# A change to a kernel

A Trainium2 kernel in raw Bass. Each change is traced through the code before it is run; then its result is given, and at the end why.

## The inputs

From the reference program:

~~~python
D_MODEL = 1024
BATCH = 1
SEQ = 256
DEPTH = 1
N_META = 16
GDN_HEADS = 8
GDN_DK = 128
GDN_DV = 128
CONV_WIDTH = 4
CHUNK = 64
ATT_HEADS = 8
ATT_KV_HEADS = 2
ATT_HD = 128
ATT_GROUP = ATT_HEADS // ATT_KV_HEADS
IDX_HEADS = 8
IDX_HD = 64
TOPK_MAX = 256
Q_BLOCK = 128
ROPE_THETA = 10000.0
D_FF = 4 * D_MODEL
EPS = 1e-6
GDN_QK_W = GDN_HEADS * GDN_DK
GDN_V_W = GDN_HEADS * GDN_DV
ATT_Q_W = ATT_HEADS * ATT_HD
ATT_KV_W = ATT_KV_HEADS * ATT_HD
SPLITS = (GDN_QK_W, GDN_QK_W, GDN_V_W, GDN_V_W, GDN_HEADS, GDN_HEADS,
          ATT_Q_W, ATT_KV_W, ATT_KV_W, IDX_HEADS * IDX_HD, IDX_HD, IDX_HEADS,
          D_MODEL, D_MODEL)
N_IN = sum(SPLITS)
DEPTH_2 = 2
HEAD_DIM = 64
MIX_HEADS = 12
MIX_WIDTH = MIX_HEADS * HEAD_DIM
MEM_HEADS = 4
MEM_WIDTH = MEM_HEADS * HEAD_DIM
MEM_LEN = 256
CONV_WIDTH_2 = 3
ROPE_DIM = HEAD_DIM // 4
ROPE_THETA_2 = 500000.0
MOBA_BLOCK = 256
MOBA_TOPK = 3
MOBA_Q_CHUNK = 16
D_FF_2 = 2816
N_EXPERTS = 8
TOP_K = 2
LN_EPS = 1e-5
def setup_inputs(seed=0):
    out = dict(first_inputs(seed))
    for name, value in second_inputs(seed + 1).items():
        if name != "x":
            out[name + "_2"] = value
    return out
def setup_inputs(seed=0):
    import zlib
    import numpy as np
    out = dict(_drawn_inputs(seed))
    spreads = {}
    factors = {'post_mlp_norm': 2.806}
    for name, (base, spread) in spreads.items():
        noise = np.random.default_rng([zlib.crc32(name.encode()), seed]).standard_normal(out[name].shape)
        drawn = base * np.exp(spread * noise) if base else spread * noise
        out[name] = jnp.asarray(drawn.astype(out[name].dtype))
    for name, factor in factors.items():
        out[name] = (out[name] * factor).astype(out[name].dtype)
    return out
~~~

## The kernel

This version passes the check below. Parts that the changes do not touch are left out, as marked.

~~~python
from contextlib import ExitStack
import numpy as np
import concourse.bass as bass
from concourse import mybir
F32 = mybir.dt.float32
F32R = mybir.dt.float32r
I32 = mybir.dt.int32
U32 = mybir.dt.uint32
ALU = mybir.AluOpType
ACT = mybir.ActivationFunctionType
AX = mybir.AxisListType.X
P = 128
NM = 16
SEQ = 256
# ... lines 15 to 84 left out
        self.now, self.passed, self.cast, self.last, self.tallied = None, {}, {}, None, None
    def stage(self, name):
        self.now = f"{self.name}_{name}"
    def did(self, *events):
        n = self.counts.total[self.now] = self.counts.total.get(self.now, 0) + 1
        self.last = (self.now, n)
        for ev in events:
            self.counts.value[ev] = (self.now, n)
        return self.sem(self.now), 1
# ... lines 94 to 100 left out
    def wait_ge(self, *events):
        for ev in events:
            name, n = self.counts.value.get(ev, (None, 0)) if isinstance(self.e, Idle) else self.counts.value[ev]
            if n > self.passed.get(name, 0):
                self.passed[name] = n
                self.e.wait_ge(self.sem(name), n)
    def wait_all(self, name):
        self.wait_ge(*[("end", name, other) for other in ("pe", "dve", "act", "pool")])
class Banks:
# ... lines 110 to 113 left out
        self.turn, self.held, self.at, self.kept = 0, {}, {}, []
    def take(self, q, *key, keep=False):
        b = self.turn
        while b in self.kept:
            b = (b + 1) % len(self.banks)
        if keep:
            self.kept.append(b)
        self.turn = (b + 1) % len(self.banks)
        if b in self.held:
            q.wait_ge(*self.read.get(self.held[b], {}))
        self.held[b] = key
        self.at[key] = b
        return self.banks[b]
    def __call__(self, *key):
        return self.banks[self.at[key]]
    def full(self, *key):
        self.kept.remove(self.at[key])
    def drop(self, key, *events):
        for ev in events:
            self.read.setdefault(key, {})[ev] = True
# ... lines 134 to 138 left out
        self.tag, self.blocks, self.at, self.slot, self.before = tag, [], {}, [], []
    def add(self, name, parts, shape):
        self.at[name] = len(self.blocks)
        self.blocks.append((parts, shape))
# ... lines 143 to 149 left out
def program(nc, A, cst, out):
    off, ncst = layout()
    ctx = ExitStack()
    with ctx:
# ... lines 154 to 165 left out
        C = sb("consts", [P, ncst])
# ... lines 167 to 173 left out
        plays, banks = emit(A, cst, out, sem, counts, off, arena, arena_r, ring, ring_r, hi_ring, C, vec, sm, posi, ix, flag, bank)
# ... lines 175 to 183 left out
        def _(e):
            pe(e)
        @block.vector
        def _(e):
            dve(e)
        @block.scalar
        def _(e):
            act(e)
        @block.gpsimd
        def _(e):
            pool(e)
        @block.sync
        def _(e):
            sp(e)
def emit(A, cst, out, sem, counts, off, arena, arena_r, ring, ring_r, hi_ring, C, vec, sm, posi, ix, flag, bank):
    def cc(name, a=0, b=None):
        o, n = off[name]
        return C[:, o + a:o + (n if b is None else b)]
# ... lines 202 to 207 left out
    def at(o, *dims, of=arena):
        n = int(np.prod(dims))
        assert o + n <= ARN, o + n
        return shaped(of[:, o:o + n], dims)
# ... lines 212 to 216 left out
    def bc(ap, n):
        return ap.unsqueeze(1).to_broadcast([P, n, P])
# ... lines 219 to 224 left out
    B = Banks([b[:, :] for b in bank])
    nX = Pair(*[shaped(ring_r[:, NRAW * BLK + 8 * T * j:NRAW * BLK + 8 * T * (j + 1)], (8, T)) for j in range(2)])
    X = Pair(nX.hi[:, :, 0:SEQ], nX.lo[:, :, 0:SEQ])
    ident, ones = cc("ident"), cc("ones")
    def source(w, k0, nk, c0, gw):
        return w[k0 * P:(k0 + nk) * P, c0:c0 + gw].rearrange("(k p) n -> p k n", p=P)
    def whole(v):
        return v
    W, WO = Weights("w"), Weights("o")
    win = A["w_in"][0]
    def weigh(name, w, c0, ncols):
        for g in range(ncols // 256):
            W.add((name, g), [(whole, source(w, 0, 8, c0 + 256 * g, 256))], (8, 256))
    def weigh_rows(name, w, KT):
        for hf in range(2):
# ... lines 240 to 254 left out
    W.blocks[0] = ([(lambda v, h=h: v[:, 4 * h:4 * h + 4, :], source(win, 4 * h, 4, C_IN["gk"], 256)) for h in range(2)], (8, 256))
# ... lines 256 to 260 left out
    for name in ("aq", "gate_a", "gate_b"):
        weigh(name, win, C_IN[name], 1024)
    weigh("wa", A["w_branch_gdn"][0], 0, 1024)
    weigh("wb", A["w_branch_dsa"][0], 0, 1024)
    weigh_rows("wo", A["w_out"][0], 8)
    for layer in range(2):
        weigh(("mk", layer), A["w_mem_kv_2"][layer], 0, 256)
        weigh(("mv", layer), A["w_mem_kv_2"][layer], 256, 256)
    weigh("mlp_up", A["w_up"][0], 0, 4096)
    weigh_rows("mlp_dn", A["w_down"][0], 32)
    weigh("uc", A["w_in_a_2"][0], 768, 768)
    weigh("uh", A["w_in_a_2"][0], 1536, 768)
    weigh(("qm", 0), A["w_in_a_2"][0], 2304, 256)
    weigh("ub", A["w_in_a_2"][0], 0, 768)
    weigh_rows(("o", 0), A["w_o_2"][0], 8)
    for j in range(11):
# ... lines 277 to 286 stand in the diff
    weigh_experts(WO)
    W.place(first_expert, NRAW, [NRAW, NRAW + 1] + [(first_expert + j) % NRAW for j in range(NRAW)])
    WO.place(0, NRAW, list(range(NBIG)))
# ... lines 290 to 293 left out
    def sp_blocks(q, of):
        for i, (parts, (k, n)) in enumerate(of.blocks):
            a = of.slot[i] * BLK
            slot = shaped(ring[:, a:a + k * n], (k, n))
            if of.before[i] is not None:
                q.wait_ge(("used", of.tag, of.before[i]))
# ... lines 300 to 309 left out
    def act_high(q, upto, of=None):
        of = of or W
        for i in range(q.cast.get(of.tag, 0), min(upto, len(of.blocks) - 1) + 1):
            m = int(np.prod(of.blocks[i][1]))
            a, b = of.slot[i] * BLK, (i % NHI) * BLK
            q.wait_ge(("in", of.tag, i))
            if i >= NHI:
                q.wait_ge(("used", of.tag, i - NHI))
            q.e.copy(hi_ring[:, b:b + m], ring[:, a:a + m]).then_inc(*q.did(("hi", of.tag, i)))
            q.cast[of.tag] = i + 1
    POOL_LOW = [W.at["aq", r] for r in range(1, 4)]
    def dve_low(q, upto, of=None):
        of = of or W
        for i in range(q.cast.get(of.tag, 0), min(upto, len(of.blocks) - 1) + 1):
            m = int(np.prod(of.blocks[i][1]))
            a, b = of.slot[i] * BLK, (i % NHI) * BLK
            q.cast[of.tag] = i + 1
            if of is W and i in POOL_LOW:
                continue
            q.wait_ge(("hi", of.tag, i))
            q.e.tensor_tensor(ring_r[:, a:a + m], ring[:, a:a + m], hi_ring[:, b:b + m].bitcast(F32), ALU.subtract).then_inc(*q.did(("lo", of.tag, i)))
# ... lines 331 to 336 left out
        q.e.matmul(ps, a[0], b[0], start=first, stop=False)
        q.e.matmul(ps, a[0], b[1], start=False, stop=False)
        return q.e.matmul(ps, a[1], b[0], start=False, stop=last)
    def pe_tiles(q, name, g, tile, x, x0, n, ready, j0=None):
# ... lines 341 to 343 left out
        for m in range(many):
# ... lines 345 to 347 left out
            for k in range(8):
                q.wait_ge(*ready(k))
                t = mm3(q, ps[:, 0:n], (w.hi[:, k, m * P:(m + 1) * P], w.lo[:, k, m * P:(m + 1) * P]),
                        (x.hi[:, k, x0:x0 + n], x.lo[:, k, x0:x0 + n]), k == 0, k == 7)
            t.then_inc(*q.did(("ps", tile, j), *([("used", W.tag, i)] if m == many - 1 else [])))
            yield j
    def pe_linear(q, name, g, tile, x, x0, n, ready, after=None):
        for j in pe_tiles(q, name, g, tile, x, x0, n, ready):
            if after is not None:
                after(j)
    def pe_opening(q, parts, x, x0, n, ready):
# ... lines 359 to 364 left out
                tiles.append((B.take(q, tile, 2 * g + m), w, m, [("ps", tile, 2 * g + m)] + ([("used", W.tag, i)] if m else [])))
        for k in range(8):
            q.wait_ge(*ready(k))
            for ps, w, m, ends in tiles:
                t = mm3(q, ps[:, 0:n], (w.hi[:, k, m * P:(m + 1) * P], w.lo[:, k, m * P:(m + 1) * P]),
                        (x.hi[:, k, x0:x0 + n], x.lo[:, k, x0:x0 + n]), k == 0, k == 7)
                if k == 7:
                    t.then_inc(*q.did(*ends))
    def pe_tokens(q, name, g, tile, x, ready, c):
        i = W.at[name, g]
        w = halves(i, W)
        q.wait_ge(("lo", W.tag, i))
        ps = B.take(q, tile, 2 * g + c)
        for k in range(8):
            q.wait_ge(*ready(k))
            t = mm3(q, ps[:, 0:256], (x.hi[:, k, c * P:(c + 1) * P], x.lo[:, k, c * P:(c + 1) * P]), (w.hi[:, k, :], w.lo[:, k, :]), k == 0, k == 7)
        t.then_inc(*q.did(("ps", tile, 2 * g + c), *([("used", W.tag, i)] if c else [])))
# ... lines 382 to 400 left out
    for key, n in VECTORS:
# ... lines 402 to 442 left out
    gains, qt = at(21304, 2, 1024), [at(20000 + SEQ * j, SEQ) for j in range(4)]
# ... lines 444 to 448 left out
    cos2, sin2 = C[:, later + 520:later + 776], C[:, later + 776:later + 1032]
    mix2 = pair_at(6656, 8, SEQ)
    kx, vx = at(10752, 6, SEQ), at(12288, 2, 12 * 65)
    memT, memin = Pair(at(4224, 8, SEQ, of=arena_r), at(20736, 8, SEQ, of=arena_r)), at(2176, 2, 1024)
    ang, kf = at(20480, SEQ), at(20736, SEQ)
    qm = at(13856, 2, SEQ)
# ... lines 455 to 461 stand in the diff
    lg, m8b, gt2, oh = at(8192, 2, 8), at(8208, 2, 8), at(8224, 2, 8), at(8240, 2, 2, 8)
    ixf, sel, ge, posm, cnt = at(8272, 2, 8), at(8288, 2, 8), at(8304, 2, 8), at(8320, 2, 8), at(8336, 8)
    lgT = at(8344, SEQ)
# ... lines 465 to 473 left out
    vx4 = vx.rearrange("p a (h d) -> p a h d", d=65)
    alpha = float(4 ** 0.25)
    def sp_first(q):
        q.e.dma_start(C[:, 0:2 * P], cst[:, 0:2 * P]).then_inc(*q.landed("in_ident", ("in", "ident")))
        q.e.dma_start(min_, A["meta_tokens"]).then_inc(*q.landed("in_meta", ("in", "meta")))
        for a in range(2):
            q.e.dma_start(xin[:, a, :], A["x"][0, a * P:(a + 1) * P, :]).then_inc(*q.landed(f"in_x{a}", ("in", "x", a)))
        q.e.dma_start(rows[0:nvec, 0, :], A["vectors"][0:nvec, :]).then_inc(*q.landed("in_vec"))
        q.e.dma_start(rows[0:96, 1, :], A["vectors"][nvec:nvec + 96, :]).then_inc(*q.landed("in_vec", ("in", "vec")))
        q.e.dma_start(wsm, A["gate_weights"].rearrange("p (k n) -> p k n", n=24)).then_inc(*q.landed("in_small", ("in", "small")))
    def sp_smalls(q):
        q.e.dma_start(dtb, A["dt_bias"].to_broadcast([P, 8])).then_inc(*q.landed("in_gate"))
        q.e.dma_start(alog, A["a_log"].to_broadcast([P, 8])).then_inc(*q.landed("in_gate", ("in", "gate")))
        q.e.dma_start(posi[:, :], A["positions_2"].to_broadcast([P, SEQ])).then_inc(*q.landed("in_pos", ("in", "pos")))
        q.e.dma_start(wr, A["w_router_2"][0].rearrange("(k p) n -> p k n", p=P)).then_inc(*q.landed("in_router", ("in", "router")))
# ... lines 489 to 499 left out
        ps = B.take(q, "stir", name)
        for _ in range(n):
            q.e.matmul(ps[:, 0:P], ident, ident, start=True, stop=True).then_inc(*q.did())
    def pe_load(q):
        q.wait_ge(("in", "ident"))
        pe_stir(q, 0, 10)
        for j, n in ((0, nvec), (1, 96)):
            q.wait_ge(("in", "vec"))
            ps = B.take(q, "rows", j)
            q.e.transpose(ps[:, 0:n], rows[0:n, j, :], cc("ident")[0:n, 0:n]).then_inc(*q.did(("ps", "rows", j)))
# ... lines 510 to 514 left out
        for k in range(8):
            q.wait_ge(("lo", "half", k // 4), ("x", "n", k))
            for m in range(2):
                t = mm3(q, tiles[m][:, 0:T], (w.hi[:, k, m * P:(m + 1) * P], w.lo[:, k, m * P:(m + 1) * P]), (nX.hi[:, k, :], nX.lo[:, k, :]), k == 0, k == 7)
                if k == 7:
                    t.then_inc(*q.did(("ps", "gk", m), *([("used", W.tag, 0)] if m else [])))
            if k < 2:
                pe_turn_token(q, k + 6)
        ps = B.take(q, "small", 0)
# ... lines 524 to 589 left out
    def pe_gate_rows(q):
        for c, t0, n in ((0, 16, P), (1, 16 + P, P), (2, 0, NM)):
            q.wait_ge(("smallT",))
            ps = B.take(q, "g3", c)
            q.e.transpose(ps[0:n, 0:24], smallT[0:24, t0:t0 + n], cc("ident")[0:24, 0:24]).then_inc(*q.did(("ps", "g3", c)))
    def pe_gate_meta(q):
        q.wait_ge(("gmb",), ("in", "const"))
        ps = B.take(q, "rep")
        q.e.matmul(ps[:, 0:16], cc("Rep")[0:NM, :], gmb[0:NM, :], start=True, stop=True).then_inc(*q.did(("ps", "rep")))
    def pe_gate_sums(q):
        q.wait_ge(("gG",), ("gB",))
        ps = B.take(q, "cum")
# ... lines 602 to 604 left out
        q.e.matmul(ps[:, 33:34], cc("OB"), gG[:, 16:17], start=True, stop=True).then_inc(*q.did(("ps", "cum")))
# ... lines 606 to 634 left out
            q.e.tensor_tensor(aT[0:n, 8 * c:8 * c + 8], ps[0:n, 8:16], dtb[0:n, :], ALU.add).then_inc(*q.did(("at", c)))
# ... lines 636 to 653 left out
    def dve_gate_meta(q):
        q.wait_ge(("ps", "rep"), ("in", "const"))
        q.e.tensor_tensor(hm[:, 0:8], B("rep")[:, 0:8], cc("hmask"), ALU.mult).then_inc(*q.did())
        q.e.tensor_tensor(hm[:, 8:16], B("rep")[:, 8:16], cc("hmask"), ALU.mult).then_inc(*q.did(("hm",)))
        B.drop(("rep",), ("hm",))
        q.wait_ge(("hm",))
        q.e.tensor_reduce(gG[:, 16:17], hm[:, 0:8], AX, ALU.add).then_inc(*q.did(("gG",)))
        q.e.tensor_reduce(gB[:, 16:17], hm[:, 8:16], AX, ALU.add).then_inc(*q.did(("gB",)))
# ... lines 662 to 689 left out
        ps = B.take(q, "decay", g[0])
# ... lines 691 to 694 left out
        ps, gl = B("decay", g[0]), slice(g[0], g[-1] + 1)
# ... lines 696 to 702 left out
        ps = B("decay", g[0])
# ... lines 704 to 709 left out
    def pool_decays(q, g):
# ... lines 711 to 713 left out
        q.e.tensor_tensor(AT[:, gl, :], dec[:, gl, :], bc(msk[1], len(g)), ALU.mult).then_inc(*q.did(("AT0", g[0])))
# ... lines 715 to 718 left out
        ps = B.take(q, "beta", g[0])
# ... lines 720 to 727 left out
    def act_channels(q, name, i):
        dst, w0, c0 = chan[name]
# ... lines 730 to 735 left out
    def act_silu(q, name, j):
        dst, _, c0 = chan[name]
        q.wait_ge(("conv", c0 + j))
        q.e.activation(dst[:, j, :], dst[:, j, :], ACT.Silu).then_inc(*q.did(("silu", name, j)))
    def dve_channels(q, name, i):
        dst, w0, c0 = chan[name]
# ... lines 742 to 786 left out
        ps = B.take(q, "kT", g[0])
# ... lines 788 to 790 left out
        ps = B.take(q, "kk", g[0])
# ... lines 792 to 809 left out
        ps = B.take(q, "vT", g[0])
# ... lines 811 to 820 left out
        ps = B.take(q, "qk", g[0])
# ... lines 822 to 827 left out
            q.e.scalar_tensor_tensor(out=dec[:, m, :], in0=B("qk", g[0])[:, x * P:(x + 1) * P], scalar=rk[:, m:m + 1], in1=dec[:, m, :], op0=ALU.mult, op1=ALU.mult).then_inc(*q.did(("att", g[0])))
# ... lines 829 to 987 left out
    def dve_substitute(q, i):
        n, c0 = 16 - i, i // 2
# ... lines 990 to 1009 left out
        ps = B.take(q, "D0", g[0])
# ... lines 1011 to 1022 left out
        ps = B.take(q, "my", b)
# ... lines 1024 to 1030 left out
        ps = B.take(q, "mDT", b)
# ... lines 1032 to 1056 left out
        ps = B.take(q, "vn16")
# ... lines 1058 to 1111 left out
        ps = B.take(q, "y", i)
# ... lines 1113 to 1118 left out
        ps = B.take(q, "DT", i)
# ... lines 1120 to 1287 left out
        ps = B.take(q, "osum")
# ... lines 1289 to 1320 left out
    def pe_rope(q, tile, d, rot, *events):
        n = d.shape[-1]
        ps = B.take(q, "rope", *tile)
        q.wait_ge(*events)
        q.e.matmul(ps[:, 0:n], rot, d, start=True, stop=True).then_inc(*q.did(("ps", "rope", *tile)))
    def pool_rope(q, tile, d, cosn):
        q.wait_ge(("ps", "rope", *tile))
        q.e.tensor_tensor(d, d, cosn, ALU.mult).then_inc(*q.did(("rcos", *tile)))
    def dve_rope_sin(q, tile, d, sinn, tmps, c, free):
        n = d.shape[-1]
        q.wait_ge(("ps", "rope", *tile), *free)
# ... lines 1332 to 1336 left out
        q.e.tensor_tensor(d, d, tmps[c % 3][:, 0:n], ALU.add).then_inc(*q.did(("roped", *tile)))
# ... lines 1338 to 1341 left out
                dve_rope_sin(q, tile, d, sinn, tmps, c, [("roped", *items[a - 3 + c][0])] if a else [])
# ... lines 1343 to 1345 left out
        for c, (k0, n) in enumerate(((0, NM), (NM, P), (NM + P, P))):
# ... lines 1347 to 1396 left out
        for c, (k0, n) in enumerate(((0, NM), (NM, P), (NM + P, P))):
# ... lines 1398 to 1411 left out
        nk = NM + P * (qt + 1)
# ... lines 1413 to 1428 left out
        q.e.tensor_tensor(scores[:, nk - P:nk], scores[:, nk - P:nk], cc("CB", P, 2 * P), ALU.add).then_inc(*q.did(("taken", qt, -1)))
# ... lines 1430 to 1437 left out
        for qt in range(2):
# ... lines 1439 to 1442 left out
            q.e.tensor_tensor(mb[:, qt, nk - P:nk], mb[:, qt, nk - P:nk], cc("CB", P, 2 * P), ALU.add).then_inc(*q.did(("mb", qt)))
# ... lines 1444 to 1476 left out
    class Heads:
# ... lines 1478 to 1489 left out
        def get(self, i):
            u, qt = self.items[i]
            return self.units[u], qt, self.units[u]["nk"](qt)
        def seen(self, i):
            return [(j, a, n) for j, (a, n) in enumerate(self.segs) if a < self.get(i)[2]]
    def pe_attention(q, H, filler=iter(())):
        nm, N = H.name, len(H.items)
        for i in range(N + 5):
            if i < N:
# ... lines 1499 to 1501 left out
                q.e.matmul(ps[:, 0:nk], u["q"][:, qt * P:(qt + 1) * P], u["k"][:, 0:nk], start=True, stop=True).then_inc(*q.did(("ps", nm, "qk", i)))
# ... lines 1503 to 1519 left out
        for _ in filler:
            pass
    def act_attention(q, H, filler=iter(())):
        nm, N = H.name, len(H.items)
        for i in range(N + 5):
            if i < N:
# ... lines 1526 to 1528 left out
                q.wait_ge(("top", nm, i))
                if i >= 4:
                    q.wait_ge(("ps", nm, "pt", i - 4))
                q.e.activation(pb[:, 0:nk], src, ACT.Exp, bias=s[:, 0:1], accum_out=s[:, 1:2]).then_inc(*q.did(("exp", nm, i)))
                if u["bias"] is None:
                    B.drop((nm, "qk", i), ("exp", nm, i))
            if 0 <= i - 3 < N:
# ... lines 1536 to 1542 left out
                full = [j for j, a, n in use if n == P]
# ... lines 1544 to 1551 left out
        for _ in filler:
            pass
    def dve_attention(q, H, filler=iter(())):
        nm, N = H.name, len(H.items)
        for i in range(N + 6):
# ... lines 1557 to 1561 left out
            if i < N:
                u, qt, nk = H.get(i)
                s, src = H.st[i % 4], B(nm, "qk", i)[:, 0:nk]
                q.wait_ge(("ps", nm, "qk", i))
                if u["bias"] is not None:
                    if i >= 3:
                        q.wait_ge(("exp", nm, i - 3))
# ... lines 1569 to 1572 left out
                q.e.tensor_reduce(s[:, 0:1], src, AX, ALU.max, negate=True).then_inc(*q.did(("top", nm, i)))
            if 0 <= i - 1 < N:
                s, pb, nk = H.st[(i - 1) % 4], H.Pb[(i - 1) % 4], H.get(i - 1)[2]
                q.wait_ge(("exp", nm, i - 1))
# ... lines 1577 to 1581 left out
        for _ in filler:
# ... lines 1583 to 1652 left out
    def sp_x_again(q):
        q.wait_all("dsa")
        q.e.dma_start(xin2, A["x"][0].rearrange("(a p) d -> p a d", p=P)).then_inc(*q.landed("in_x2", ("in", "x2")))
        sp_gain(q, "wo", "post_mix_norm", mix_gain)
    def act_keep(q, name, j, dst):
        q.wait_ge(("ps", name, j))
        q.e.copy(dst[:, j, :], B(name, j)[:, 0:SEQ]).then_inc(*q.did((name, j)))
        B.drop((name, j), (name, j))
    def dve_keep(q, name, j, dst):
        q.wait_ge(("ps", name, j))
        q.e.tensor_copy(dst[:, j, :], B(name, j)[:, 0:SEQ]).then_inc(*q.did((name, j)))
        B.drop((name, j), (name, j))
    def sp_memory(q):
        q.wait_ge(("ps", "wa", 7))
        q.e.dma_start(memin, A["mem_2"][0].rearrange("(a p) d -> p a d", p=P)).then_inc(*q.landed("in_mem", ("in", "mem")))
# ... lines 1668 to 1682 left out
    def act_memory(q, layer):
        act_keep(q, ("mk", layer), 0, kms[layer])
        act_keep(q, ("mk", layer), 1, kms[layer])
# ... lines 1686 to 1690 left out
    def row_blocks(name, KT):
        return [(hf, k0, min(4, KT - k0)) for hf in range(2) for k0 in range(0, KT, 4)]
    def row_banks(hf, c):
        return [(hf, c, p) for p in range(2)] if hf and c else [(hf, c)]
    def row_key(tile, r, c):
        hf = r // 2
        return (tile, hf, c, r % 2) if hf and c else (tile, hf, c)
# ... lines 1698 to 1730 stand in the diff
        two = [B.take(q, "turned", ln, k) for k in range(0, 8, 2)]
        for c in range(2):
            for hf in range(2):
                q.wait_ge(("z", ln, c, hf))
# ... lines 1735 to 1741 left out
    def act_weighed(q, ln, bufs, ks):
        for k in ks:
            act_split(q, X.hi[:, k, :], bufs[k % 4], ("q", ln, k), ("xhi", ln, k))
    def dve_weighed(q, ln, bufs, ks, gain, offset=None):
# ... lines 1746 to 1771 left out
    def dve_row_sum(q, name, c, sums, root):
        q.e.tensor_reduce(root[:, c:c + 1], sums[:, c, :], AX, ALU.add).then_inc(*q.did(("rowsum", name, c)))
# ... lines 1774 to 1781 left out
        for hf in range(2):
            part = slice(512 * hf, 512 * hf + 512)
            q.e.scalar_tensor_tensor(out=xr[:, c, part], in0=src[:, c, part], scalar=root[:, c:c + 1], in1=more[:, c, part], op0=ALU.mult, op1=ALU.add).then_inc(*q.did((*event, c, hf)))
    def sp_gain(q, name, key, dst):
        r = vrows[key]
        q.e.dma_start(dst, A["vectors"][r:r + 8, :].rearrange("a (o b) -> o (a b)", o=1).to_broadcast([P, 1024])).then_inc(*q.landed("in_gain", ("in", "gain", name)))
    def pe_mix(q):
        for hf in pe_rows(q, "wo", 8, "wo", mg, lambda k: [("mg", k)]):
# ... lines 1790 to 1799 left out
        for hf, k0, nk in row_blocks("wo", 8):
# ... lines 1801 to 1828 left out
        for hf, k0, nk in row_blocks("wo", 8):
# ... lines 1830 to 1882 left out
        for hf, k0, nk in row_blocks("mlp_dn", 32):
# ... lines 1884 to 1899 left out
    def dve_mlp(q):
# ... lines 1901 to 1908 left out
        for hf, k0, nk in row_blocks("mlp_dn", 32):
# ... lines 1910 to 1912 left out
            if (hf, k0) == (1, 12):
# ... lines 1914 to 1916 left out
                q.e.tensor_scalar(cos2, kf, -2.0, 1.0, ALU.mult, ALU.add).then_inc(*q.did(("cos2",)))
# ... lines 1918 to 1929 left out
    def dve_angles(q):
# ... lines 1931 to 1937 left out
        q.e.tensor_scalar(ang, ang, cc("inv2"), None, ALU.mult).then_inc(*step())
        for big in (4096.0, 1.0):
            rest, parts = two_pi * big, []
# ... lines 1941 to 1969 left out
        q.wait_ge(("ps", tile, r, c), *free)
# ... lines 1971 to 1980 left out
        for hf in range(2):
# ... lines 1982 to 1999 left out
    def sp_gains(q, ln, names, li, *free):
        q.wait_ge(*free)
        for y, key in enumerate(names):
            r = vrows[key] + 8 * li
            q.e.dma_start(gains[:, y, :], A["vectors"][r:r + 8, :].rearrange("a (o b) -> o (a b)", o=1).to_broadcast([P, 1024])).then_inc(*q.landed("in_gains", ("in", "gains", ln)))
    class Pairs:
        def __init__(self, name, units, o):
            self.name, self.units = name, units
            self.items = [(u, qt, par) for u in range(len(units)) for qt in range(2) for par in range(2)]
            self.prob = [at(o + 512 * j, 512) for j in range(3)]
            self.turn = [at(o + 1536 + 512 * j, 512) for j in range(3)]
            self.rows = [at(o + 3072 + 256 * j, 2, P) for j in range(2)]
            self.top = [at(o + 3584 + 2 * j, 2) for j in range(4)]
            self.share = [at(o + 3592 + 2 * j, 2, 1) for j in range(2)]
        def get(self, i):
            u, qt, par = self.items[i]
            return self.units[u], qt, par, 1 if self.units[u]["causal"] and qt == 0 else 2
    def pe_pairs(q, H):
        nm, N = H.name, len(H.items)
        for i in range(N + 6):
            if i < N and i % 2 == 0:
                u, qt, par, nj = H.get(i)
                both = [B.take(q, nm, "qk", i + y) for y in range(2)]
                for e in range(2):
                    q.wait_ge(*u["t"](e))
                    for y in range(2):
                        rows = slice(64 * y, 64 * y + 64)
                        t = q.e.matmul(both[y][:, e * nj * P:(e + 1) * nj * P], u["q"][rows, e, qt * P:(qt + 1) * P], u["k"][rows, e, 0:nj * P], start=True, stop=True)
                        if e:
                            t.then_inc(*q.did(("ps", nm, "qk", i + y)))
            if 0 <= i - 2 < N:
                nj = H.get(i - 2)[3]
                pb = H.prob[(i - 2) % 3]
                ps = B.take(q, nm, "pt", i - 2)
                q.wait_ge(("exp", nm, i - 2))
                for x in range(2 * nj):
                    t = q.e.transpose(ps[:, x * P:(x + 1) * P], pb[:, x * P:(x + 1) * P], ident)
                t.then_inc(*q.did(("ps", nm, "pt", i - 2)))
            if 0 <= i - 3 < N:
                u, qt, par, nj = H.get(i - 3)
                pt = H.turn[(i - 3) % 3]
                ps = B.take(q, nm, "o", i - 3)
                q.wait_ge(("pt", nm, i - 3), *u["tv"])
                for e in range(2):
                    for j in range(nj):
                        x = e * nj + j
                        t = q.e.matmul(ps[:, 65 * e:65 * e + 65], pt[:, x * P:(x + 1) * P], u["v"](j, 2 * e + par), start=(j == 0), stop=(j == nj - 1))
                t.then_inc(*q.did(("ps", nm, "o", i - 3)))
            if 0 <= i - 5 < N and (i - 5) % 2:
                n = (i - 5) // 2
                ps = B.take(q, nm, "ot", n)
                q.wait_ge(("rows", nm, i - 5), ("rows", nm, i - 6))
                for e in range(2):
                    t = q.e.transpose(ps[:, e * P:(e + 1) * P], H.rows[n % 2][:, e, :], ident)
                t.then_inc(*q.did(("ps", nm, "ot", n)))
            yield
    def act_pairs(q, H):
        nm, N = H.name, len(H.items)
        for i in range(N + 6):
            if i < N:
                nj = H.get(i)[3]
                ps, pb = B(nm, "qk", i), H.prob[i % 3]
                q.wait_ge(("top", nm, i))
                if i >= 3:
                    q.wait_ge(("ps", nm, "pt", i - 3))
                for e in range(2):
                    part = slice(e * nj * P, (e + 1) * nj * P)
                    q.e.activation(pb[:, part], ps[:, part], ACT.Exp, bias=H.top[i % 4][:, e:e + 1]).then_inc(*q.did(("exp", nm, i)))
                B.drop((nm, "qk", i), ("exp", nm, i))
            if 0 <= i - 2 < N:
                n = 2 * H.get(i - 2)[3] * P
                q.wait_ge(("ps", nm, "pt", i - 2))
                if i - 2 >= 3:
                    q.wait_ge(("ps", nm, "o", i - 5))
                q.e.copy(H.turn[(i - 2) % 3][:, 0:n], B(nm, "pt", i - 2)[:, 0:n]).then_inc(*q.did(("pt", nm, i - 2)))
                B.drop((nm, "pt", i - 2), ("pt", nm, i - 2))
            if 0 <= i - 5 < N and (i - 5) % 2:
                u, qt = H.get(i - 5)[0:2]
                n, k = (i - 5) // 2, u["k2"]
                act_split(q, mix2.hi[:, k:k + 2, qt * P:(qt + 1) * P], B(nm, "ot", n)[:, 0:SEQ].rearrange("p (e t) -> p e t", e=2), ("ps", nm, "ot", n), ("ohi", nm, n))
            yield
    def dve_pairs(q, H):
        nm, N = H.name, len(H.items)
        for i in range(N + 6):
            if i < N:
                u, qt, par, nj = H.get(i)
                ps = B(nm, "qk", i)[:, 0:2 * nj * P].rearrange("p (e k) -> p e k", e=2)
                q.wait_ge(("ps", nm, "qk", i))
                if u["causal"]:
                    last = ps[:, :, (nj - 1) * P:nj * P]
                    q.e.tensor_tensor(last, last, bc(cc("CB", P, 2 * P), 2), ALU.add).then_inc(*q.did(("masked", nm, i)))
                    q.wait_ge(("masked", nm, i))
                if i >= 4:
                    q.wait_ge(("exp", nm, i - 4))
                q.e.tensor_reduce(H.top[i % 4], ps, AX, ALU.max, negate=True).then_inc(*q.did(("top", nm, i)))
            if 0 <= i - 4 < N:
                par = H.get(i - 4)[2]
                n = (i - 4) // 2
                ps = B(nm, "o", i - 4)[:, 0:130].rearrange("p (e d) -> p e d", e=2)
                rs = H.share[i % 2]
                q.wait_ge(("ps", nm, "o", i - 4))
                q.e.reciprocal(rs, ps[:, :, 64:65]).then_inc(*q.did(("share", nm, i - 4)))
                q.wait_ge(("share", nm, i - 4))
                if n >= 2:
                    q.wait_ge(("ps", nm, "ot", n - 2))
                q.e.tensor_tensor(H.rows[n % 2][:, :, 64 * par:64 * par + 64], ps[:, :, 0:64], rs.to_broadcast([P, 2, 64]), ALU.mult).then_inc(*q.did(("rows", nm, i - 4)))
                B.drop((nm, "o", i - 4), ("rows", nm, i - 4))
            if 0 <= i - 5 < N and (i - 5) % 2:
                u, qt = H.get(i - 5)[0:2]
                n, k, part = (i - 5) // 2, u["k2"], slice(qt * P, (qt + 1) * P)
                dve_split(q, mix2.hi[:, k:k + 2, part], mix2.lo[:, k:k + 2, part], B(nm, "ot", n)[:, 0:SEQ].rearrange("p (e t) -> p e t", e=2), ("ohi", nm, n), ("mix2", nm, k, qt))
                B.drop((nm, "ot", n), ("mix2", nm, k, qt))
            yield
    def advance(pairs, n):
        for _ in range(n):
            next(pairs, None)
    def finish(pairs):
        for _ in pairs:
            pass
    def paired(nm, k):
        return [("mix2", nm, k - k % 2, qt) for qt in range(2)]
    def memory_pairs(layer):
        return [dict(q=qm, k=kms[layer], v=lambda j, h: vms[layer][:, j, h, :], causal=False, k2=6,
                     t=lambda e: [("raw", ("qm", layer), e), (("mk", layer), e)], tv=[("mv", layer, 0), ("mv", layer, 1), ("mv1",)])]
# ... lines 2124 to 2126 left out
    def pe_layer0(q):
# ... lines 2128 to 2132 left out
        pairs = pe_pairs(q, mem0)
# ... lines 2134 to 2138 left out
    def act_scaled(q, name, j, dst):
        act_raw(q, name, j, dst[:, j, :], 0.125)
    def act_layer0(q):
# ... lines 2142 to 2151 left out
        pairs = act_pairs(q, mem0)
# ... lines 2153 to 2157 left out
        for hf, k0, nk in row_blocks(("o", 0), 8):
# ... lines 2159 to 2162 left out
    def dve_layer0(q):
# ... lines 2164 to 2180 left out
        pairs = dve_pairs(q, mem0)
# ... lines 2182 to 2191 left out
        for hf, k0, nk in row_blocks(("o", 0), 8):
# ... lines 2193 to 2223 left out
        for hf, k0, nk in row_blocks("dd", 22):
# ... lines 2225 to 2228 left out
    def dve_dense(q):
        rest = dve_both_weighed(q, "a0")
        for j in range(11):
# ... lines 2232 to 2239 left out
            if j >= 2:
                next(rest, None)
        dve_split(q, gg.hi[:, 21, :], gg.lo[:, 21, :], gtmp[21 % 4], ("gghi", 21), ("gg", 21))
        for hf, k0, nk in row_blocks("dd", 22):
            dve_low(q, W.at["dd", hf, k0] + 2)
            if k0 == 20:
                dve_rows_summed(q, "dd", hf, "b0", lambda c: [("y", "a0", c)])
        dve_weighed(q, "b0", qt, range(8), vrows["ln2_g_2"], vrows["ln2_b_2"])
        q.mark("dense")
    def pool_dense(q):
# ... lines 2250 to 2299 stand in the diff
        for k in range(8):
            q.wait_ge(("ps", "turned", "a1", k - k % 2))
            q.e.activation(yT[:, k, :], turned_part("a1", k), ACT.Identity, bias=vcol("ln1_b_2", 8 + k), scale=vcol("ln1_g_2", 8 + k)).then_inc(*q.did(("yT", "a1", k)))
            B.drop(("turned", "a1", k - k % 2), ("yT", "a1", k))
        q.mark("layer1")
    def dve_rope_two(q, items, tmps, r):
        q.wait_ge(("sin2",))
        for c in range(2):
            tile, d = items[2 * r + c]
# ... lines 2309 to 2341 stand in the diff
                dve_rows_summed(q, "o1", hf, "a1", lambda c: [("y", "b0", c)])
        for _ in dve_both_weighed(q, "a1"):
            pass
        q.mark("layer1")
    def pool_layer1(q):
# ... lines 2347 to 2356 stand in the diff
    def pe_router(q):
        q.wait_ge(("in", "router"))
        two = [B.take(q, "logits", c) for c in range(2)]
# ... lines 2360 to 2366 left out
        for c in range(2):
            ps = B.take(q, "place", c)
            t = q.e.matmul(ps[:, 0:8], cc("U"), sel[:, c, :], start=True, stop=(c == 0))
# ... lines 2370 to 2372 left out
        ps = B.take(q, "count")
# ... lines 2374 to 2383 left out
    def dve_router(q):
# ... lines 2385 to 2399 left out
        for c in range(2):
            q.wait_ge(("ixf", c))
            for r in range(2):
                q.e.tensor_scalar(oh[:, c, r, :], cc("iota8"), ixf[:, c, r:r + 1], None, ALU.is_equal).then_inc(*q.did(("oh", c)))
# ... lines 2404 to 2428 left out
        q.e.tensor_reduce(cnt[:, 0:1], B("count")[:, 0:8], AX, ALU.max).then_inc(*q.did(("most",)))
# ... lines 2430 to 2456 left out
    def dve_pick_ones(q, R, x):
# ... lines 2458 to 2460 left out
        for y in range(2):
            for c in range(2):
                q.e.tensor_scalar(pm[:, c, P * y:P * y + P], cc("iota", R.base, R.base + P), posm[:, c, x + y:x + y + 1], None, ALU.is_equal).then_inc(*q.did(("pm", R.tag, x)))
# ... lines 2464 to 2489 left out
        ps = R.banks.take(q, R.tag, "turn", x, f)
# ... lines 2491 to 2500 left out
    def pe_up(q, R, x):
        y0 = P * (x % 2)
        for j, (c0, n, nk) in enumerate(UPS):
            for side in range(2):
                ps = R.banks.take(q, R.tag, "up", x, j, side)
                for k0 in range(0, 8, nk):
# ... lines 2507 to 2512 left out
                    ends = [("ps", R.tag, "up", x, j, side), ("upped", R.tag, x)] if k == 7 else []
                    t.then_inc(*q.did(("used", R.tag, i), *ends))
            if j:
                pe_turn(q, R, x, 4 * j - 4)
    def act_up(q, R, x):
        for j, (c0, n, nk) in enumerate(UPS):
# ... lines 2519 to 2522 left out
            q.e.activation(hh[:, c0:c0 + n], R.banks(R.tag, "up", x, j, 0)[:, 0:n], ACT.Silu).then_inc(*q.did(("hsilu", R.tag, x, j)))
# ... lines 2524 to 2528 left out
        for j, (c0, n, nk) in enumerate(UPS):
# ... lines 2530 to 2537 left out
    def pe_down(q, R, x):
        ps = [R.banks.take(q, R.tag, "down", x, hf) for hf in range(2)]
        for f0 in range(0, 22, 2):
# ... lines 2541 to 2551 left out
            t.then_inc(*q.did(("used", R.tag, i), ("ps", R.tag, "down", x, 1)))
# ... lines 2553 to 2560 left out
        for hf in range(2):
# ... lines 2562 to 2568 left out
        for hf in range(2):
# ... lines 2570 to 2654 left out
        for y, key in enumerate(("ln2_g_2", "ln2_b_2")):
# ... lines 2656 to 2868 left out
~~~

## The check

Each version is built for the chip and then run in the instruction-level simulator with its race detector on. The run must end, and the outputs must be finite and agree with the reference within bounds. A version can fail by a data race, a semaphore race, a deadlock, NaN or inf, wrong values, a read of memory that it has not written, or a refusal by the build. The simulator fills memory that was never written with NaN and refuses most reads of bytes that still belong to an earlier tile.

## Change 1, to the kernel above

~~~diff
--- before.py
+++ after.py
@@ -277,10 +277,10 @@
         W.add(("dg", j), [(whole, source(A["w_gu_dense_2"][0], 0, 8, 256 * j, 256))], (8, 256))
         W.add(("du", j), [(whole, source(A["w_gu_dense_2"][0], 0, 8, 2816 + 256 * j, 256))], (8, 256))
     weigh_rows("dd", A["w_down_dense_2"][0], 22)
-    weigh("kx", A["w_kv_shared_2"], 0, 768)
-    weigh("vx", A["w_kv_shared_2"], 768, 768)
-    weigh("qx", A["w_q_b_2"][0], 0, 768)
-    weigh(("qm", 1), A["w_q_b_2"][0], 768, 256)
+    second = {"kx": (A["w_kv_shared_2"], 0), "vx": (A["w_kv_shared_2"], 768), "qx": (A["w_q_b_2"][0], 0), ("qm", 1): (A["w_q_b_2"][0], 768)}
+    for name, g in (("kx", 0), ("kx", 1), ("qx", 0), ("vx", 0), ("qx", 1), ("vx", 1), ("kx", 2), (("qm", 1), 0), ("qx", 2), ("vx", 2)):
+        w, c0 = second[name]
+        W.add((name, g), [(whole, source(w, 0, 8, c0 + 256 * g, 256))], (8, 256))
     weigh_rows(("o", 1), A["w_o_2"][1], 8)
     first_expert = len(W.blocks)
     weigh_experts(W)
@@ -455,7 +455,7 @@
     uc, zp = at(14368, 6, SEQ), at(15904, 6, SEQ + 2)
     qx = at(14368, 6, SEQ)
     rope_q = [at(15904 + SEQ * j, SEQ) for j in range(3)]
-    rope_k = [at(13856 + SEQ * j, SEQ) for j in range(3)]
+    rope_k = [at(20304 + SEQ * j, SEQ) for j in range(3)]
     gg = pair_at(6656, 22, SEQ)
     gtmp = [at(17920 + SEQ * j, SEQ) for j in range(4)]
     xt = pair_at(4096, 2, 1024)
@@ -1698,33 +1698,44 @@
     def row_part(tile, r, c):
         a = 0 if r // 2 and c else 256 * (r % 2)
         return B(*row_key(tile, r, c))[:, a:a + 256]
-    def pe_row_block(q, name, KT, tile, x, ready, hf, k0, key):
+    def pe_row_block(q, name, KT, tile, x, ready, hf, k0, key, ks=None):
         i = W.at[name, hf, k0]
         w = halves(i, W)
         nk = W.blocks[i][1][0]
         c, last = key[1], key == row_banks(hf, 1)[-1]
         part = slice(0, 512) if len(key) == 2 else slice(256 * key[2], 256 * key[2] + 256)
         q.wait_ge(("lo", W.tag, i))
-        for k in range(k0, k0 + nk):
+        for k in ks or range(k0, k0 + nk):
             q.wait_ge(*ready(k))
             t = mm3(q, B(tile, *key)[:, 0:part.stop - part.start], (x.hi[:, k, c * P:(c + 1) * P], x.lo[:, k, c * P:(c + 1) * P]),
                     (w.hi[:, k - k0, part], w.lo[:, k - k0, part]), k == 0, k == KT - 1)
-        ends = [("used", W.tag, i)] if last else []
+        ends = [("used", W.tag, i)] if last and k == k0 + nk - 1 else []
         if k0 + nk == KT:
             ends += [("ps", tile, 2 * hf + r, c) for r in ((0, 1) if len(key) == 2 else (key[2],))]
         if ends:
             t.then_inc(*q.did(*ends))
-    def pe_rows(q, name, KT, tile, x, ready):
+    def pe_rows_begun(q, name, KT, tile, x, ready):
+        keys = row_banks(0, 0) + row_banks(0, 1)
+        for key in keys:
+            B.take(q, tile, *key, keep=True)
+        for k in range(4):
+            for key in keys:
+                pe_row_block(q, name, KT, tile, x, ready, 0, 0, key, (k,))
+            yield
+        for key in keys:
+            B.full(tile, *key)
+    def pe_rows(q, name, KT, tile, x, ready, begun=False):
         starts = list(range(0, KT, 4))
         for hf in range(2):
             keys = row_banks(hf, 0) + row_banks(hf, 1)
-            for key in keys:
-                B.take(q, tile, *key)
+            if hf or not begun:
+                for key in keys:
+                    B.take(q, tile, *key)
             for k0 in starts[:-2]:
                 for key in keys:
                     pe_row_block(q, name, KT, tile, x, ready, hf, k0, key)
             for key in keys:
-                for k0 in starts[-2:]:
+                for k0 in starts[-1:] if begun and not hf else starts[-2:]:
                     pe_row_block(q, name, KT, tile, x, ready, hf, k0, key)
             yield hf
     def pe_norm(q, ln, src):
@@ -2250,50 +2261,73 @@
         q.mark("dense")
     ROPE_K = [(("kx", j), kx[:, j, :]) for j in range(6)]
     ROPE_Q = [(("qx", j), qx[:, j, :]) for j in range(6)]
-    moba = Pairs("moba", memory_pairs(1) + [
+    groups_of_heads = [
         dict(q=qx[:, k:k + 2, :], k=kx[:, k:k + 2, :], v=lambda j, h, k=k: vx4[:, j, 2 * k + h, :], causal=True, k2=k,
-             t=lambda e, k=k: [("roped", "qx", k + e), ("roped", "kx", k + e)], tv=[("vx", k), ("vx", k + 1), ("vx1",)]) for k in (0, 2, 4)], 16672)
+             t=lambda e, k=k: [("roped", "qx", k + e), ("roped", "kx", k + e)], tv=[("vx", k), ("vx", k + 1), ("vx1",)]) for k in (0, 2, 4)]
+    moba = Pairs("moba", groups_of_heads[0:2] + memory_pairs(1) + groups_of_heads[2:3], 16672)
     def xb0(k):
         return [("x", "b0", k)]
+    def pe_ropes(q, kind, r):
+        for tile, d in (ROPE_K if kind == "k" else ROPE_Q)[2 * r:2 * r + 2]:
+            pe_rope(q, tile, d, cc("R16"), tile if kind == "k" else ("raw", *tile))
+    def moba_ready(k):
+        return paired("moba", k)
     def pe_layer1(q):
+        pairs = pe_pairs(q, moba)
         pe_opening(q, [("kx", r, "kx") for r in range(2)], X, 0, SEQ, xb0)
-        pe_linear(q, "kx", 2, "kx", X, 0, SEQ, xb0)
-        for r in range(3):
-            for c in range(2):
-                pe_tokens(q, "vx", r, "vx", X, xb0, c)
-            for tile, d in ROPE_K[2 * r:2 * r + 2]:
-                pe_rope(q, tile, d, cc("R16"), tile)
-        for r in range(3):
-            pe_linear(q, "qx", r, "qx", X, 0, SEQ, xb0)
-            if r:
-                for tile, d in ROPE_Q[2 * r - 2:2 * r]:
-                    pe_rope(q, tile, d, cc("R16"), ("raw", *tile))
+        pe_linear(q, "qx", 0, "qx", X, 0, SEQ, xb0)
+        pe_ropes(q, "k", 0)
+        for c in range(2):
+            pe_tokens(q, "vx", 0, "vx", X, xb0, c)
+        pe_ropes(q, "q", 0)
+        pe_linear(q, "qx", 1, "qx", X, 0, SEQ, xb0, lambda j: advance(pairs, 2))
+        pe_ropes(q, "k", 1)
+        for c in range(2):
+            pe_tokens(q, "vx", 1, "vx", X, xb0, c)
+        pe_ropes(q, "q", 1)
+        pe_linear(q, "kx", 2, "kx", X, 0, SEQ, xb0, lambda j: advance(pairs, 2))
         pe_linear(q, ("qm", 1), 0, ("qm", 1), X, 0, SEQ, xb0)
+        pe_ropes(q, "k", 2)
+        pe_linear(q, "qx", 2, "qx", X, 0, SEQ, xb0, lambda j: advance(pairs, 2))
+        pe_tokens(q, "vx", 2, "vx", X, xb0, 0)
+        pe_ropes(q, "q", 2)
+        pe_tokens(q, "vx", 2, "vx", X, xb0, 1)
         q.mark("tokens")
-        for tile, d in ROPE_Q[4:6]:
-            pe_rope(q, tile, d, cc("R16"), ("raw", *tile))
-        finish(pe_pairs(q, moba))
-        finish(pe_rows(q, ("o", 1), 8, "o1", mix2, lambda k: paired("moba", k)))
+        advance(pairs, 2)
+        for _ in pe_rows_begun(q, ("o", 1), 8, "o1", mix2, moba_ready):
+            advance(pairs, 2)
+        finish(pairs)
+        finish(pe_rows(q, ("o", 1), 8, "o1", mix2, moba_ready, True))
         pe_norm(q, "a1", xv)
         q.mark("layer1")
     def act_layer1(q):
-        for r in range(3):
-            act_high(q, W.at["kx", r] + 2)
-            if r == 0:
-                q.wait_all("dense")
-            act_keep(q, "kx", 2 * r, kx)
-        for r in range(3):
-            act_high(q, W.at["vx", r] + 2)
-        for r in range(3):
-            act_high(q, W.at["qx", r] + 2)
-            if r == 0:
-                q.wait_ge(("roped", "kx", 5))
-            for j in (2 * r, 2 * r + 1):
-                act_scaled(q, "qx", j, qx)
+        pairs = act_pairs(q, moba)
+        act_high(q, W.at["kx", 0] + 2)
+        q.wait_all("dense")
+        act_keep(q, "kx", 0, kx)
+        act_high(q, W.at["kx", 1] + 2)
+        act_keep(q, "kx", 2, kx)
+        act_high(q, W.at["qx", 0] + 2)
+        for j in range(2):
+            act_scaled(q, "qx", j, qx)
+        act_high(q, W.at["vx", 0] + 2)
+        act_high(q, W.at["qx", 1] + 2)
+        for j in (2, 3):
+            act_scaled(q, "qx", j, qx)
+            advance(pairs, 2)
+        act_high(q, W.at["vx", 1] + 2)
+        act_high(q, W.at["kx", 2] + 2)
+        act_keep(q, "kx", 4, kx)
+        advance(pairs, 4)
         act_high(q, W.at[("qm", 1), 0] + 2)
         for j in range(2):
             act_scaled(q, ("qm", 1), j, qm)
-        finish(act_pairs(q, moba))
+        act_high(q, W.at["qx", 2] + 2)
+        for j in (4, 5):
+            act_scaled(q, "qx", j, qx)
+            advance(pairs, 2)
+        act_high(q, W.at["vx", 2] + 2)
+        finish(pairs)
         for hf, k0, nk in row_blocks(("o", 1), 8):
             act_high(q, W.at[("o", 1), hf, k0] + 2)
         act_norm_roots(q, "a1")
@@ -2309,33 +2343,47 @@
             dve_rope_sin(q, tile, d, sin2, tmps, c, [("roped", *items[2 * r - 2 + c][0])] if r else [])
         for c in range(2):
             dve_rope_add(q, *items[2 * r + c], tmps, c)
+    def dve_values(q, r):
+        for c in range(2):
+            q.wait_ge(("ps", "vx", 2 * r + c))
+            q.e.tensor_copy(vx4[:, c, 4 * r:4 * r + 4, 0:64], B("vx", 2 * r + c)[:, 0:256].rearrange("p (h d) -> p h d", d=64)).then_inc(*q.did(("vx", 2 * r + c)))
+            B.drop(("vx", 2 * r + c), ("vx", 2 * r + c))
     def dve_layer1(q):
         rest = dve_both_weighed(q, "b0")
-        for r in range(3):
-            dve_low(q, W.at["kx", r] + 2)
-            if r == 0:
-                q.wait_all("dense")
-            dve_keep(q, "kx", 2 * r + 1, kx)
-            if r:
-                next(rest)
-        for r in range(3):
-            dve_low(q, W.at["vx", r] + 2)
-            for c in range(2):
-                q.wait_ge(("ps", "vx", 2 * r + c))
-                q.e.tensor_copy(vx4[:, c, 4 * r:4 * r + 4, 0:64], B("vx", 2 * r + c)[:, 0:256].rearrange("p (h d) -> p h d", d=64)).then_inc(*q.did(("vx", 2 * r + c)))
-                B.drop(("vx", 2 * r + c), ("vx", 2 * r + c))
-            dve_rope_two(q, ROPE_K, rope_k, r)
-        for r in range(3):
-            dve_low(q, W.at["qx", r] + 2)
-            if r:
-                dve_rope_two(q, ROPE_Q, rope_q, r - 1)
-            else:
-                next(rest)
+        pairs = dve_pairs(q, moba)
+        dve_low(q, W.at["kx", 0] + 2)
+        q.wait_all("dense")
+        dve_keep(q, "kx", 1, kx)
+        dve_low(q, W.at["kx", 1] + 2)
+        dve_keep(q, "kx", 3, kx)
+        dve_low(q, W.at["qx", 0] + 2)
+        next(rest)
+        dve_rope_two(q, ROPE_K, rope_k, 0)
+        dve_low(q, W.at["vx", 0] + 2)
+        next(rest)
+        dve_values(q, 0)
+        dve_rope_two(q, ROPE_Q, rope_q, 0)
+        dve_low(q, W.at["qx", 1] + 2)
+        advance(pairs, 4)
+        dve_rope_two(q, ROPE_K, rope_k, 1)
+        dve_low(q, W.at["vx", 1] + 2)
+        dve_values(q, 1)
+        dve_rope_two(q, ROPE_Q, rope_q, 1)
+        dve_low(q, W.at["kx", 2] + 2)
+        advance(pairs, 2)
+        dve_keep(q, "kx", 5, kx)
+        advance(pairs, 2)
         dve_low(q, W.at[("qm", 1), 0] + 2)
         next(rest)
-        next(rest, None)
+        dve_rope_two(q, ROPE_K, rope_k, 2)
+        dve_low(q, W.at["qx", 2] + 2)
+        advance(pairs, 4)
+        dve_low(q, W.at["vx", 2] + 2)
+        next(rest)
+        dve_values(q, 2)
         dve_rope_two(q, ROPE_Q, rope_q, 2)
-        finish(dve_pairs(q, moba))
+        finish(rest)
+        finish(pairs)
         for hf, k0, nk in row_blocks(("o", 1), 8):
             dve_low(q, W.at[("o", 1), hf, k0] + 2)
             if k0 == 4:
@@ -2347,10 +2395,9 @@
         q.wait_all("dense")
         q.e.memset(vx4[:, :, :, 64:65], 1.0).then_inc(*q.did(("vx1",)))
         q.wait_ge(("cos2",))
-        for tile, d in ROPE_K:
-            pool_rope(q, tile, d, cos2)
-        for tile, d in ROPE_Q:
-            pool_rope(q, tile, d, cos2)
+        for r in range(3):
+            for tile, d in ROPE_K[2 * r:2 * r + 2] + ROPE_Q[2 * r:2 * r + 2]:
+                pool_rope(q, tile, d, cos2)
         q.mark("layer1")
     def ya1(k):
         return ("yT", "a1", k)
~~~

### Trace

1. The hunks, in order.
- Weight list: blocks of `kx`, `vx`, `qx`, `("qm", 1)` now go kx0, kx1, qx0, vx0, qx1, vx1, kx2, qm, qx2, vx2. Call the first one s; the last is s+9, and `o1` starts at s+10.
- `rope_k` moves from 13856 to 20304 (3 x 256, ending at 21072).
- `pe_row_block` gains `ks`; new `pe_rows_begun` takes two banks with `keep=True`; `pe_rows` gains `begun`.
- `moba` units are reordered: heads k=0, k=2, memory, k=4. `Pairs` stays at 16672.
- `pe_layer1`, `act_layer1` and `dve_layer1` advance the `moba` generators between projections; `dve_values` is split out; Pool ropes alternate K and Q.

2. Block order against use. PE uses kx0, kx1 (opening), qx0, vx0, qx1, vx1, kx2, qm, qx2, vx2, which equals the new list. ACT's `act_high` calls reach s+2, s+3, s+4, and so on up to s+11; DVE's `dve_low` calls reach the same marks in the same order. Each conversion is asked for before PE needs it, so the lists agree.

3. `rope_k` space. `moba` uses 16672 up to `share`, 16672+3592+4 = 20268. `rope_k` begins at 20304, so these do not meet. The range overlaps `qt` (20000 to 21024), `ang` and `kf`. `qt` is filled in the dense stage, and DVE's `q.wait_all("dense")` stands before the first rope. The body of `dve_both_weighed` is left out, so whether it touches that range is not decided here.

4. The removed wait `("roped", "kx", 5)` guarded old `rope_k` (13856 to 14624) against writes of `qm` (13856) and `qx` (14368). With `rope_k` at 20304 that overlap is gone, so the wait's removal leaves nothing bare.

5. Early trips. `pe_ropes(q, "k", 0)` waits `("kx", 0)`, `("kx", 1)`: ACT keeps tile 0, DVE tile 1. `pe_ropes(q, "q", 0)` waits raw qx from ACT's `act_scaled`. DVE then does rope K0, values 0, rope Q0, and only then `advance(pairs, 4)`. Pool's order K0, Q0, K1, Q1 matches PE's. Up to here each wait has an earlier producer.

6. PE steps 0 to 3 run inside `pe_linear(q, "qx", 1, ...)`: steps 0, 1 after tile qx2; steps 2, 3 after tile qx3. Step 2 needs exp 0 (ACT step 0, after `top` 0 from DVE step 0). Step 3 takes `pt` 1, then `o` 0, and needs `pt` 0 copied by ACT step 2. DVE's four steps are 0 to 3; none of them reaches `0 <= i - 4`, so none consumes an `o` bank. These steps complete.

7. Does bank reuse hold when other work sits between step 3 and step 4? `take` walks the banks round robin and waits for the previous holder: `q.wait_ge(*self.read.get(self.held[b], {}))`. The key `("moba", "o", 0)` is released only by `B.drop((nm, "o", i - 4), ("rows", nm, i - 4))`, in DVE step 4.

8. The takes after `o` 0, the last take of step 3:
- +1, +2: `pe_ropes(q, "k", 1)`, one take per tile.
- +3, +4: `pe_tokens` vx1, c = 0 and 1.
- +5, +6: `pe_ropes(q, "q", 1)`.
- +7: tile kx4 of `pe_linear(q, "kx", 2, ...)`.
- +8: step 4, `both = [B.take(q, nm, "qk", i + y) for y in range(2)]`, first element qk 4.

`kept` is empty here; `pe_rows_begun` fills it only later. The Trainium skill's PSUM page gives 8 banks of 2 KiB per partition, and a causal score tile with nj=2 already fills 512 fp32, one whole bank. With 8 banks, +8 is the bank of `o` 0. So PE waits `("rows", "moba", 0)` before it issues the qk 4 matmul.

9. Can DVE give rows 0 first? Its order after steps 0 to 3 is rope K1, low, values 1, rope Q1, low to s+8, then `advance(pairs, 2)`, which is step 4. In step 4 the part `if i < N` comes first, with `q.wait_ge(("ps", nm, "qk", i))`, i = 4. The reciprocal and the rows 0 multiply come after it in the same in-order stream. DVE therefore waits for qk 4, and PE, before qk 4, waits for rows 0. Neither moves.

10. Do unseen lines rescue this? The take in `pe_tiles` lies in lines left out. If it happens per tile, the count is as above. If both kx tiles were taken up front, kx5 would be +8 and would wait for rows 0 before qk 4 all the same. Fewer than 8 banks would only bring the wait earlier. The `read` table must be filled before PE's emission for existing bank waits to work at all; the branch on `Idle` in `wait_ge` fits such a dry pass. In the earlier code steps 3 and 4 were adjacent, so qk 4 followed `o` 0 by one take and this distance of 8 never arose.

11. Does ACT break the cycle? ACT has done steps 0 to 3 and conversions to s+8, then keeps kx4 and stops in step 4 on `top` 4, which DVE step 4 has not produced. It supplies neither missing event.

12. The remaining places, briefly. `pe_rows_begun` keeps banks for `(0, 0)` and `(0, 1)`; k = 0 is issued after 14 PE steps, by when the turned tiles of units k2 = 0 and 2 (steps 6, 8, 10, 12) are issued, so `moba_ready` for k up to 3 is reachable on its own terms. The `used` event moves to k = 3 of the last key, and `pe_rows` with `begun` resumes at `starts[-1:]` = [4], so every k is summed once. Start and stop flags fall on k = 0 and k = 7 as needed.

13. Weighing. The possible overlap of `rope_k` with hidden code is only a question. The cycle of PE (rows 0 before qk 4) and DVE (qk 4 before rows 0) follows from the printed order and holds on every schedule, so the run is expected to stop in the second layer at attention step 4, before any output of that layer exists.

Verdict before the run: it deadlocks (chance of passing: 5 in 100).

### Result

The version deadlocked.

~~~text
DeadlockException: Deadlock detected!
simulate(): machine quiescent with 68 timeline(s) still parked — deadlock:
  core 0 I-17860: parked on SemWait { wait: SyncWait { sync_type: semaphore, id: 110, ant_name: Some("pe_layer1"), wait_mode: sem_ge_imm, wait_value: Some(29), wait_reg: None }, receive_overhead_ns: 7 }
  core 0 I-21340: parked on SemWait { wait: SyncWait { sync_type: semaphore, id: 123, ant_name: Some("dve_layer1"), wait_mode: sem_ge_imm, wait_value: Some(41), wait_reg: None }, receive_overhead_ns: 8 }
[cut]
~~~

## Trying a fix

Steps 7 to 9 found it. Recounted per printed tile, `pe_layer1` 29 is qk 4, wanted by DVE. `dve_layer1` 41 is likely `top` 4, wanted by ACT, if the left-out `next(rest)` calls add two. PE's line is cut. Rows 0 must precede the qk 4 wait.

~~~diff
--- before.py
+++ after.py
@@ -2093,15 +2093,4 @@
         nm, N = H.name, len(H.items)
         for i in range(N + 6):
-            if i < N:
-                u, qt, par, nj = H.get(i)
-                ps = B(nm, "qk", i)[:, 0:2 * nj * P].rearrange("p (e k) -> p e k", e=2)
-                q.wait_ge(("ps", nm, "qk", i))
-                if u["causal"]:
-                    last = ps[:, :, (nj - 1) * P:nj * P]
-                    q.e.tensor_tensor(last, last, bc(cc("CB", P, 2 * P), 2), ALU.add).then_inc(*q.did(("masked", nm, i)))
-                    q.wait_ge(("masked", nm, i))
-                if i >= 4:
-                    q.wait_ge(("exp", nm, i - 4))
-                q.e.tensor_reduce(H.top[i % 4], ps, AX, ALU.max, negate=True).then_inc(*q.did(("top", nm, i)))
             if 0 <= i - 4 < N:
                 par = H.get(i - 4)[2]
@@ -2116,4 +2105,15 @@
                 q.e.tensor_tensor(H.rows[n % 2][:, :, 64 * par:64 * par + 64], ps[:, :, 0:64], rs.to_broadcast([P, 2, 64]), ALU.mult).then_inc(*q.did(("rows", nm, i - 4)))
                 B.drop((nm, "o", i - 4), ("rows", nm, i - 4))
+            if i < N:
+                u, qt, par, nj = H.get(i)
+                ps = B(nm, "qk", i)[:, 0:2 * nj * P].rearrange("p (e k) -> p e k", e=2)
+                q.wait_ge(("ps", nm, "qk", i))
+                if u["causal"]:
+                    last = ps[:, :, (nj - 1) * P:nj * P]
+                    q.e.tensor_tensor(last, last, bc(cc("CB", P, 2 * P), 2), ALU.add).then_inc(*q.did(("masked", nm, i)))
+                    q.wait_ge(("masked", nm, i))
+                if i >= 4:
+                    q.wait_ge(("exp", nm, i - 4))
+                q.e.tensor_reduce(H.top[i % 4], ps, AX, ALU.max, negate=True).then_inc(*q.did(("top", nm, i)))
             if 0 <= i - 5 < N and (i - 5) % 2:
                 u, qt = H.get(i - 5)[0:2]
~~~

DVE now gives rows 0 from `o` 0, already issued in PE step 3, before it waits for qk 4, so the bank is released. A count of the later takes over eight banks, six while two are kept, finds no other cycle. The order also changes for `mem0`, whose interleaving is left out. Hidden users of the `rope_k` range or of the `moba` buffers could still show a race. Chance of passing: 77 in 100.

The patched version passed the check.

The patched version passed in the simulator and was not run on a chip. It cures the cycle and gives up only a local order: `top` i now follows rows i-4 in each DVE step, also for `mem0`. The reading of 41 rested on left-out lines; it would fit rows 0, PE's wait, if `next(rest)` added nothing. Another place, untried: move the `vx` 1 tokens behind step 4 but before step 7, whose `o` 4 waits for `("vx", 2)` and `("vx", 3)`, with the weight, ACT and DVE orders.

## Why change 1 failed

The code decides it: a `take` waits for the previous holder's readers, so an in-order consumer has to release a bank before it waits for the tile that is next put there. Steps 3 and 4 stood next to each other before the change. By the Trainium skill's queue rules, VectorE strict FIFO and TensorE's matmuls in program order, a chip would hang too (not run).

The trace in hindsight. Steps 7 to 9 decided it and hold. Step 8 took the number of banks from the Trainium skill, as the `bank` list is not printed, and step 10 covered the unseen take in `pe_tiles`. Step 3 left open whether the new `rope_k` range meets hidden readers: the patched version keeps that placement and passed in the simulator. It also keeps step 12's early rows, which therefore needed no change.

To carry over. When other bank takes are put between the steps of a software pipeline over a round-robin bank pool, count the takes from each held tile to its bank's next use, and check that the consumer's stream releases that tile before it waits for the new one, or for anything that the producer issues after it.
